# Reordering the opening phase: first weight loads and splits, the memory value projection, and a column-wise reciprocal root

A Trainium2 kernel in Tile, reviewed for correctness before it was run.

## The reference

~~~python
import jax, jax.numpy as jnp
from jax import lax
import numpy as np
D_MODEL = 1024
BATCH = 1
SEQ = 512
DEPTH = 1
CHUNK = 64
Q_BLOCK = 128
N_MEM = 256
EPS = 1e-6
GLA_HEADS = 4
GLA_DK = D_MODEL // 16
GLA_DV = D_MODEL // 8
GLA_LOWRANK = 16
GLA_TAU = 16.0
FOX_HEADS = 8
FOX_DH = D_MODEL // 16
MEM_HEADS = 4
MEM_DH = D_MODEL // 8
D_FF = 4 * D_MODEL
N_BRANCH = 3
GLA_K = GLA_HEADS * GLA_DK
GLA_V = GLA_HEADS * GLA_DV
FOX_W = FOX_HEADS * FOX_DH
MEM_W = MEM_HEADS * MEM_DH
PROJ_SIZES = (GLA_K, GLA_K, GLA_V, GLA_V, GLA_LOWRANK, FOX_W, FOX_W, FOX_W, FOX_HEADS, MEM_W, N_BRANCH * D_MODEL)
D_IN = 2 * GLA_K + 2 * GLA_V + GLA_LOWRANK + 3 * FOX_W + FOX_HEADS + MEM_W + N_BRANCH * D_MODEL
kernel_name = "hybrid_gla_fox_memory_gated_block"
def rmsnorm(x, g):
    xf = x.astype(jnp.float32)
    r = lax.rsqrt(jnp.mean(xf * xf, axis=-1, keepdims=True) + EPS)
    return (xf * r).astype(x.dtype) * g
def split_cols(t, sizes):
    offs = np.cumsum(np.array(sizes))[:-1].tolist()
    return jnp.split(t, offs, axis=-1)
def gla_chunk_causal(q, k, v, log_a):
    B, S, H, DK = q.shape
    DV = v.shape[-1]
    N = S // CHUNK
    f32 = jnp.float32
    qc = q.reshape(B, N, CHUNK, H, DK).astype(f32)
    kc = k.reshape(B, N, CHUNK, H, DK).astype(f32)
    vc = v.reshape(B, N, CHUNK, H, DV).astype(f32)
    b = jnp.cumsum(log_a.reshape(B, N, CHUNK, H, DK).astype(f32), axis=2)
    b_last = b[:, :, -1:]
    e_pos = jnp.exp(b)
    e_neg = jnp.exp(-b)
    q_pos = qc * e_pos
    a_causal = jnp.einsum('bnthd,bnshd->bnhts', q_pos, kc * e_neg)
    a_anti = jnp.einsum('bnthd,bnshd->bnhts', qc * e_neg, kc * e_pos)
    t_idx = jnp.arange(CHUNK)
    lower = t_idx[:, None] >= t_idx[None, :]
    attn = jnp.where(lower, a_causal, a_anti)
    o_intra = jnp.einsum('bnhts,bnshv->bnthv', attn, vc)
    chunk_kv = jnp.einsum('bnshd,bnshv->bnhdv', kc * jnp.exp(b_last - b), vc)
    chunk_decay = jnp.exp(b_last[:, :, 0])
    def step(state, inp):
        kv, dec = inp
        return state * dec[..., None] + kv, state
    init = jnp.zeros((B, H, DK, DV), f32)
    _, prev = lax.scan(step, init, (jnp.moveaxis(chunk_kv, 1, 0), jnp.moveaxis(chunk_decay, 1, 0)))
    prev = jnp.moveaxis(prev, 0, 1)
    o_inter = jnp.einsum('bnthd,bnhdv->bnthv', q_pos, prev)
    return (o_intra + o_inter).reshape(B, S, H, DV).astype(v.dtype)
def forgetting_attention(q, k, v, log_f):
    B, S, H, Dh = q.shape
    nb = S // Q_BLOCK
    scale = Dh ** -0.5
    F = jnp.cumsum(log_f.astype(jnp.float32), axis=1).transpose(0, 2, 1)
    kh = k.transpose(0, 2, 1, 3)
    vh = v.transpose(0, 2, 1, 3)
    qb = q.reshape(B, nb, Q_BLOCK, H, Dh).transpose(1, 0, 3, 2, 4)
    Fq = F.reshape(B, H, nb, Q_BLOCK).transpose(2, 0, 1, 3)
    k_pos = jnp.arange(S)
    def block(args):
        qi, Fi, i = args
        s = jnp.einsum('bhqd,bhkd->bhqk', qi, kh).astype(jnp.float32) * scale
        s = s + Fi[..., None] - F[:, :, None, :]
        q_pos = i * Q_BLOCK + jnp.arange(Q_BLOCK)
        mask = k_pos[None, :] <= q_pos[:, None]
        p = jax.nn.softmax(jnp.where(mask, s, -jnp.inf), axis=-1)
        return jnp.einsum('bhqk,bhkd->bhqd', p.astype(vh.dtype), vh)
    out = lax.map(block, (qb, Fq, jnp.arange(nb)))
    return out.transpose(1, 0, 3, 2, 4).reshape(B, S, H, Dh)
def memory_attention(q, mk, mv):
    scale = q.shape[-1] ** -0.5
    s = jnp.einsum('bshd,bmhd->bhsm', q, mk).astype(jnp.float32) * scale
    p = jax.nn.softmax(s, axis=-1)
    return jnp.einsum('bhsm,bmhd->bshd', p.astype(mv.dtype), mv)
def setup_inputs(seed: int = 0) -> dict:
    key = jax.random.key(seed)
    ks = jax.random.split(key, 20)
    f32 = jnp.float32
    def nrm(k, shape, fan_in):
        return jax.random.normal(k, shape, f32) * (fan_in ** -0.5)
    def gain(k, shape):
        return 1.0 + 0.02 * jax.random.normal(k, shape, f32)
    L = DEPTH
    return {
        "x": jax.random.normal(ks[0], (BATCH, SEQ, D_MODEL), f32),
        "mem": jax.random.normal(ks[1], (BATCH, N_MEM, D_MODEL), f32),
        "g_mix": gain(ks[2], (L, D_MODEL)),
        "w_in": nrm(ks[3], (L, D_MODEL, D_IN), D_MODEL),
        "w_alpha_up": nrm(ks[4], (L, GLA_LOWRANK, GLA_K), GLA_LOWRANK),
        "b_alpha": 0.02 * jax.random.normal(ks[5], (L, GLA_K), f32),
        "b_forget": jax.random.uniform(ks[6], (L, FOX_HEADS), f32, 1.0, 5.0),
        "g_gla_head": gain(ks[7], (L, GLA_HEADS, GLA_DV)),
        "g_mem": gain(ks[8], (L, D_MODEL)),
        "w_mem_kv": nrm(ks[9], (L, D_MODEL, 2 * MEM_W), D_MODEL),
        "w_gla_o": nrm(ks[10], (L, GLA_V, D_MODEL), GLA_V),
        "w_fox_o": nrm(ks[11], (L, FOX_W, D_MODEL), FOX_W),
        "w_mem_o": nrm(ks[12], (L, MEM_W, D_MODEL), MEM_W),
        "w_out": nrm(ks[13], (L, D_MODEL, D_MODEL), D_MODEL),
        "g_ffn": gain(ks[14], (L, D_MODEL)),
        "w_ff1": nrm(ks[15], (L, D_MODEL, D_FF), D_MODEL),
        "w_ff2": nrm(ks[16], (L, D_FF, D_MODEL), D_FF),
        "g_final": gain(ks[17], (D_MODEL,)),
    }
def reference(x, mem, g_mix, w_in, w_alpha_up, b_alpha, b_forget, g_gla_head, g_mem, w_mem_kv,
              w_gla_o, w_fox_o, w_mem_o, w_out, g_ffn, w_ff1, w_ff2, g_final):
    B, S, D = x.shape
    M = mem.shape[1]
    h = x
    for l in range(DEPTH):
        u = rmsnorm(h, g_mix[l])
        proj = u @ w_in[l]
        (gq, gk, gv, gg, ga, fq, fk, fv, ff, mq, gates) = split_cols(proj, PROJ_SIZES)
        log_a = jax.nn.log_sigmoid(ga @ w_alpha_up[l] + b_alpha[l]) / GLA_TAU
        o_gla = gla_chunk_causal(
            gq.reshape(B, S, GLA_HEADS, GLA_DK) * (GLA_DK ** -0.5),
            gk.reshape(B, S, GLA_HEADS, GLA_DK),
            gv.reshape(B, S, GLA_HEADS, GLA_DV),
            log_a.reshape(B, S, GLA_HEADS, GLA_DK))
        o_gla = rmsnorm(o_gla, g_gla_head[l]) * jax.nn.silu(gg.reshape(B, S, GLA_HEADS, GLA_DV))
        y_gla = o_gla.reshape(B, S, GLA_V) @ w_gla_o[l]
        log_f = jax.nn.log_sigmoid(ff + b_forget[l])
        o_fox = forgetting_attention(
            fq.reshape(B, S, FOX_HEADS, FOX_DH),
            fk.reshape(B, S, FOX_HEADS, FOX_DH),
            fv.reshape(B, S, FOX_HEADS, FOX_DH),
            log_f)
        y_fox = o_fox.reshape(B, S, FOX_W) @ w_fox_o[l]
        mkv = rmsnorm(mem, g_mem[l]) @ w_mem_kv[l]
        mk, mv = jnp.split(mkv, 2, axis=-1)
        o_mem = memory_attention(
            mq.reshape(B, S, MEM_HEADS, MEM_DH),
            mk.reshape(B, M, MEM_HEADS, MEM_DH),
            mv.reshape(B, M, MEM_HEADS, MEM_DH))
        y_mem = o_mem.reshape(B, S, MEM_W) @ w_mem_o[l]
        gt = jax.nn.sigmoid(gates.reshape(B, S, N_BRANCH, D))
        merged = gt[:, :, 0] * y_gla + gt[:, :, 1] * y_fox + gt[:, :, 2] * y_mem
        h = h + merged @ w_out[l]
        u2 = rmsnorm(h, g_ffn[l])
        h = h + jnp.square(jax.nn.relu(u2 @ w_ff1[l])) @ w_ff2[l]
    return rmsnorm(h, g_final)
_drawn_inputs = setup_inputs
def setup_inputs(seed=0):
    import zlib
    import numpy as np
    out = dict(_drawn_inputs(seed))
    spreads = {}
    factors = {'g_mix': 3.76,
     'b_alpha': 8.0,
     'g_gla_head': 23.076,
     'g_mem': 8.0,
     'g_ffn': 11.998,
     'g_final': 8.231}
    for name, (base, spread) in spreads.items():
        noise = np.random.default_rng([zlib.crc32(name.encode()), seed]).standard_normal(out[name].shape)
        drawn = base * np.exp(spread * noise) if base else spread * noise
        out[name] = __import__('jax').numpy.asarray(drawn.astype(out[name].dtype))
    for name, factor in factors.items():
        out[name] = (out[name] * factor).astype(out[name].dtype)
    return out
~~~

## The kernel before

This version passed the check below.

Parts that the change does not touch are left out, as marked.

~~~python
from contextlib import ExitStack, contextmanager
from functools import partial
from itertools import chain, islice
import concourse.bass as bass
import concourse.tile as tile
from concourse import mybir
from concourse._compat import with_exitstack
F32 = mybir.dt.float32
F32R = mybir.dt.float32r
U8 = mybir.dt.uint8
BF16 = mybir.dt.bfloat16
AF = mybir.ActivationFunctionType
ALU = mybir.AluOpType
AX = mybir.AxisListType
P = 128
D = 1024
S = 512
M = 256
KT = D // P
NT = S // P
NF = 32
EPS = 1e-6
NEG = -1e30
LINE = 128
OFF = {"gq": 0, "gk": 256, "gv": 512, "gg": 1024, "ga": 1536, "fq": 1552, "fk": 2064,
       "fv": 2576, "ff": 3088, "mq": 3096, "gate_gla": 3608, "gate_fox": 4632, "gate_mem": 5656}
def chunk_list():
    L = []
    L += [("T", "w_mem_kv", P * j) for j in range(4)]
    L += [("N", "w_mem_kv", 2 * j, 512) for j in range(4)]
    L += [("G",)]
    L += [("T", "w_in", OFF["fq"]), ("T", "w_in", OFF["fk"])]
# ... lines 33 to 52 left out
def hybrid_block(ctx, tc, chunks, wst, xT, memT, xN, cols, gffn, gfin, wup, cst, out):
    nc = tc.nc
    PSUM = bass.MemoryType.PSUM
    index = {c: i for i, c in enumerate(chunks)}
    uid = [0]
    def nm(s):
        uid[0] += 1
        return f"{s}_{uid[0]}"
    cp = ctx.enter_context(tc.tile_pool(name="const", bufs=1))
    wp = ctx.enter_context(tc.tile_pool(name="weights", bufs=3))
    pmm = ctx.enter_context(tc.tile_pool(name="pmm", bufs=4, space=PSUM))
    pa = ctx.enter_context(tc.tile_pool(name="pa", bufs=4, space=PSUM))
    dram = ctx.enter_context(tc.tile_pool(name="dram", bufs=1, space=bass.MemoryType.DRAM))
    def pool(name, side=None, bufs=1):
        return tc.tile_pool(name=name, bufs=bufs, side=side, reuse_waits="tile")
    def mmt(shape=None):
        return pmm.tile(shape or [P, 512], F32, tag="mm", name=nm("mm"))
    def at_(shape=None):
        return pa.tile(shape or [P, 512], F32, tag="a", name=nm("a"))
    def f(ap):
        return ap.bitcast(F32)
    cst_s = cp.tile([P, 6 * P], F32, name="cst_s")
    cols_s = cp.tile([P, 32], F32, name="cols_s")
    msk_s = cp.tile([P, 256], U8, name="msk_s")[:, :64]
    wup_s = cp.tile([P, 264], F32, name="wup_s")
    ident, ones, tri, tri64 = (cst_s[:, i * P:(i + 1) * P] for i in range(4))
    cmask = cst_s[:, 4 * P:5 * P]
    mhalf = cst_s[:, 5 * P + 64:6 * P]
    gmix, gmem, ghead, ones_row = cols_s[:, 0:8], cols_s[:, 8:16], cols_s[:, 16:20], cols_s[:, 20:21]
    def small(pool_, n, tag, name=None, bufs=1):
        return pool_.tile([P, LINE], F32, tag=tag, name=name or nm(tag), bufs=bufs)[:, :n]
    tsum = {(n, q): dram.tile([2 if q else 1, P, 1024], F32, name=f"T{n}_{q}") for q in range(4) for n in (1, 2, 3, 4)}
    def sum_ops():
        for q in range(4):
            for n, src, add in ((1, "11", 0), (3, "12", 0), (1, "12", 1), (3, "22", 1), (2, 1, 0), (2, "22", 1), (4, 2, 0),
                                (4, "21", 1)):
                i = index["F", q, 0 if q else 1, src] if isinstance(src, str) else None
                yield tsum[n, q], tsum[src, q] if i is None else wst[i:i + (2 if q else 1)], add
    sums = sum_ops()
    chunk_n = [0]
    def next_sum(after):
        chunk_n[0] += 1
        op = next(sums, None) if chunk_n[0] > 8 else None
        if op is not None:
            to, src, add_ = op
            if add_:
                d = nc.gpsimd.dma_start(to, src, accum_op=ALU.add, max_dma_last_dim=8192)
            else:
                d = nc.gpsimd.dma_start(to, src)
            tc.add_manual_dep(d.ins, after.name, mybir.DependencyInfo(mybir.DependencyClass.Sync, mybir.DependencyReason.DATA),
                              reason="pace")
    def load_w(key, eng=None):
        i = index[key]
        raw = wp.tile([P, 1024], F32, tag="raw", name=nm("raw"))
        (eng or nc.sync).dma_start(raw, wst[i])
        return raw
    def split_w(raw):
        hi = wp.tile([P, 1024], F32R, tag="hi", name=nm("whi"))
        lo = wp.tile([P, 1024], F32R, tag="lo", name=nm("wlo"))
        cast = nc.scalar.copy(hi, raw)
        nc.vector.tensor_tensor(lo, raw, f(hi), op=ALU.subtract)
        next_sum(cast.ins)
        return hi, lo
    def get_w(key):
        return split_w(load_w(key))
    def mm3(ps, lh, ll, rh, rl, start, stop):
        nc.tensor.matmul(ps, lh, rh, start=start, stop=False)
        nc.tensor.matmul(ps, lh, rl, start=False, stop=False)
        nc.tensor.matmul(ps, ll, rh, start=False, stop=stop)
    def gT(key, rhi, rlo, evac, n=S, mk=mmt):
        hi, lo = (t.rearrange("p (k c) -> p k c", k=KT) for t in (get_w(key) if isinstance(key[0], str) else key))
        ps = mk()
        for k in range(KT):
# ... lines 126 to 128 left out
            yield
    def gN(keys, lhs, nt, mk, evac, tail=1, get=None):
        pss = [mk() if mk else None for _ in range(nt)]
        n = len(keys)
        steps = [[j] for j in range(n - tail)] + [list(range(n - tail, n))]
        for js in steps:
            ws = {j: [t.rearrange("p (k c) -> p k c", k=2) for t in (get or get_w)(keys[j])] for j in js}
            for t in range(nt):
                pss[t] = pss[t] or mmt()
                for j in js:
                    for kk in range(2):
                        k = 2 * j + kk
                        a, b = lhs(k, slice(t * P, (t + 1) * P))
                        mm3(pss[t], a, b, ws[j][0][:, kk, :], ws[j][1][:, kk, :], k == 0, k == 2 * n - 1)
                        if k == 2 * n - 1:
# ... lines 144 to 149 left out
    def weave(steps, *gens):
        fill = chain(*gens)
        for units, *fns in steps:
            for st in fns:
                st()
            run(islice(fill, units))
        run(fill)
    def of(hi, lo):
        return lambda k, sl: (hi[:, k, sl], lo[:, k, sl])
    def split(hi, lo, src):
        nc.scalar.copy(hi, src)
        return nc.vector.tensor_tensor(lo, src, f(hi), op=ALU.subtract).ins
    @contextmanager
    def in_order():
# ... lines 164 to 168 left out
        for i in traced[start:]:
            if i.engine in (nc.scalar.engine, nc.vector.engine, nc.tensor.engine):
                if i.engine in ends:
                    tc.add_manual_dep(i, ends[i.engine].name,
                                      mybir.DependencyInfo(mybir.DependencyClass.NoSync, mybir.DependencyReason.DATA),
                                      reason="in_order")
                ends[i.engine] = i
    def sq_col(pool_, src, n, k, acc, tag):
        if k == 0:
            nc.scalar.activation(acc, src[:, 0, :], AF.Square)
        else:
            sq = pool_.tile([P, n], F32, tag=f"{tag}_sq", name=nm("sq"), bufs=3)
            nc.scalar.activation(sq, src[:, k, :], AF.Square)
            nc.vector.tensor_tensor(acc, acc, sq, op=ALU.add)
    def rms_cols(pool_, acc, n):
        ps = at_()
        for t in range(n // P):
            nc.tensor.matmul(ps[:, t:t + 1], acc[:, t * P:(t + 1) * P], ones[:, 0:1], start=True, stop=True)
        return rsqrt(pool_, ps[:, :n // P], 1.0 / D, n // P)
    def rsqrt(pool_, ss, inv, n):
        ms = pool_.tile([P, n], F32, tag="ms", name=nm("ms"), bufs=2)
        r = pool_.tile([P, n], F32, tag="rr", name=nm("rr"), bufs=2)
        nc.vector.tensor_scalar(ms, ss, inv, EPS, op0=ALU.mult, op1=ALU.add)
        nc.gpsimd.tensor_tensor(r, ms, mhalf[:, :n], op=ALU.pow)
        return r
    def bcast_rows(pool_, r, n, rb, bufs=4):
        ps = at_()
        for t in range(n // P):
            dg = pool_.tile([P, P], F32, tag="dg", name=nm("dg"), bufs=bufs)
            nc.scalar.mul(dg, ident, r[:, t:t + 1])
            nc.tensor.matmul(ps[:, t * P:(t + 1) * P], ones, dg, start=True, stop=True)
        yield
        nc.scalar.copy(rb, ps[:, :n])
# ... lines 202 to 205 left out
    uhi = up.tile([P, KT, S], F32R, tag="uhi", name="uhi")
    ulo = up.tile([P, KT, S], F32R, tag="ulo", name="ulo")
# ... lines 208 to 210 left out
    la = gp.tile([P, NT, 256], F32, name="la")
    gkT = [gp.tile([P, S], F32, name=f"gkT{j}") for j in range(2)]
    gqT = [gp.tile([P, S], F32, name=f"gqT{j}") for j in range(2)]
    both = gp.tile([P, 1024], F32R, tag="gv", name="both")
    sg = [gp.tile([P, S], F32, name=f"sg{j}") for j in range(4)]
    dct = gp.tile([P, 5 * S], F32, name="dct")
    dcs = gp.tile([P, 2 * LINE], F32, name="dcs")
    ofh = [ofp.tile([P, S], F32R, name=f"ofh{j}") for j in range(4)]
    ofl = [ofp.tile([P, S], F32R, name=f"ofl{j}") for j in range(4)]
    mkh = kvp.tile([P, 4, M], F32R, name="mkh")
    mkl = kvp.tile([P, 4, M], F32R, name="mkl")
    mvh = kvp.tile([P, 2, 512], F32R, name="mvh")
    mvl = kvp.tile([P, 2, 512], F32R, name="mvl")
    with pool("front") as fp:
        rxb = sg[3]
        xr = fp.tile([P, KT, S], F32, name="xr")
        FIRST_W = [chunks[j] for j in range(8)] + [("G",), ("T", "w_in", OFF["fq"]), ("T", "w_in", OFF["fk"])]
        raws, ready, loads = {}, {}, {}
        def first_load(i, n=1):
            late = i in (3, 4, 7, 10)
            raws[i] = (fp if late else wp).tile([P, 1024], F32, tag="lead" if late else "raw", name=nm("raw"),
                                                bufs=2 if late else 3)
            for j in range(n):
                sl = slice(j * 1024 // n, (j + 1) * 1024 // n)
                loads[i] = (nc.scalar if n > 1 and j in (1, 2) else nc.sync).dma_start(raws[i][:, sl], wst[index[FIRST_W[i]]][:, sl]).ins
                if n > 1:
                    yield
        def first_high(i, n=1, j=0):
            if i not in ready:
                ready[i] = [wp.tile([P, 1024], F32R, tag=g, name=nm(g)) for g in ("hi", "lo")]
            sl = slice(j * 1024 // n, (j + 1) * 1024 // n)
            cast = nc.scalar.copy(ready[i][0][:, sl], raws[i][:, sl])
            if i > 4:
                next_sum(cast.ins)
        def first_low(i, n=1, j=0):
            sl = slice(j * 1024 // n, (j + 1) * 1024 // n)
            nc.vector.tensor_tensor(ready[i][1][:, sl], raws[i][:, sl], f(ready[i][0][:, sl]), op=ALU.subtract)
        def first_split(i, n=1, j=0):
            first_high(i, n, j)
            first_low(i, n, j)
        def first_w(i):
            run(first_load(i))
            first_split(i)
        get_plain = get_w
        def get_first(key):
            return ready[FIRST_W.index(key)]
        get_w = get_first
        mxh = fp.tile([P, KT, M], F32R, name="mxh")
        mxl = fp.tile([P, KT, M], F32R, name="mxl")
        xacc = dct[:, :S]
        warm = fp.tile([P, 1], F32, name="warm")
        nc.vector.memset(warm, 0.0)
        wz = fp.tile([P, 512], BF16, name="wz")
        nc.gpsimd.memset(wz, 0.0)
        ps = at_()
        for _ in range(11):
            nc.tensor.matmul(ps, wz[:, :P], wz, start=True, stop=True)
        kv = {}
        def mem_in(k):
            return sg[k // 2][:, k % 2 * M:k % 2 * M + M] if k < 6 else dct[:, 4 * S + (k - 6) * M:4 * S + (k - 5) * M]
        def mk_raw(h):
            return gkT[h // 2][:, (h % 2) * M:(h % 2) * M + M]
        def mk_proj(h):
            return gT(("T", "w_mem_kv", P * h), mxh, mxl, lambda ps: kv.update({h: ps}), n=M)
        def mk_take(h):
            nc.scalar.copy(mk_raw(h), kv[h][:, :M])
        def x_squares(*ks):
            for k in ks:
                sq_col(fp, xr, S, k, xacc, "x")
        with in_order():
            nc.scalar.activation(warm, warm, AF.Exp)
            nc.scalar.dma_start(cols_s, cols)
            quarters = first_load(0, 4)
            for j in range(4):
                to = sg[j] if j < 3 else dct[:, 4 * S:5 * S]
                nc.sync.dma_start(to.rearrange("p (k t) -> p k t", k=2), memT[:, 2 * j:2 * j + 2])
                next(quarters)
            def x_load(j):
                nc.sync.dma_start(xr[:, 2 * j:2 * j + 2], xT[:, 2 * j:2 * j + 2])
            run(first_load(1), first_load(2))
            x_load(0)
            run(first_load(3))
            for j in range(1, 4):
                x_load(j)
            nc.sync.dma_start(cst_s[:, :2 * P], cst[:, :2 * P])
            nc.sync.dma_start(cst_s[:, 5 * P:], cst[:, 5 * P:])
            run(first_load(4))
            for k in range(KT):
                m = mem_in(k)
                nc.scalar.mul(mxh[:, k, :], m, gmem[:, k:k + 1])
                nc.vector.scalar_tensor_tensor(mxl[:, k, :], m, gmem[:, k:k + 1], f(mxh[:, k, :]),
                                               op0=ALU.mult, op1=ALU.subtract)
                if k % 2 == 0:
                    first_split(0, 4, k // 2)
            first_split(1, 2, 0)
            first_split(1, 2, 1)
            first_split(2)
            x_squares(0, 1)
            run(mk_proj(0))
            first_split(3)
            x_squares(2, 3)
            run(mk_proj(1))
            x_squares(4, 5, 6, 7)
            run(mk_proj(2))
            mk_take(0)
            mk_take(1)
            first_split(4)
            run(mk_proj(3))
            rx = rms_cols(fp, xacc, S)
            first_w(5)
            mk_take(2)
            mk_take(3)
            mv = gN([("N", "w_mem_kv", 2 * j, 512) for j in range(4)], of(mxh, mxl), 2, mmt,
                    lambda t, ps: kv.update({("v", t): ps}))
            for i in (6, 7):
                run(first_load(i))
            g_raw = load_w(("G",))
            for i in (9, 10):
                run(first_load(i))
            run(islice(mv, 6))
            put = bcast_rows(fp, rx, S, rxb)
            next(put)
            first_high(6)
            first_high(7)
            run(put)
            first_low(6)
            run(islice(mv, 6))
            with tc.issue_after(loads[7]):
                nc.sync.dma_start(cst_s[:, 2 * P:5 * P], cst[:, 2 * P:5 * P])
                nc.sync.dma_start(wup_s, wup)
            ends = {}
            def x_high(k):
                nc.vector.scalar_tensor_tensor(xr[:, k, :], xr[:, k, :], gmix[:, k:k + 1], rxb, op0=ALU.mult, op1=ALU.mult)
                ends[0] = nc.scalar.copy(uhi[:, k, :], xr[:, k, :]).ins
            def x_low(k):
                ends[1] = nc.vector.tensor_tensor(ulo[:, k, :], xr[:, k, :], f(uhi[:, k, :]), op=ALU.subtract).ins
            x_high(0)
            x_high(1)
            first_low(7)
            run(mv)
            x_low(0)
            raw3, w3 = (t.rearrange("p (k c) -> p k c", k=KT) for t in (g_raw, both))
            nc.scalar.copy(both, g_raw)
            low = slice(64, P)
            nc.vector.tensor_tensor(w3[:, :, low], raw3[:, :, low], f(w3[:, :, low]), op=ALU.subtract)
            first_high(9)
            x_high(2)
            x_low(1)
            first_low(9)
            x_high(3)
            x_low(2)
            first_split(10)
            for k in range(4, KT):
                x_high(k)
                x_low(k - 1)
            x_low(KT - 1)
            for t in range(2):
                nc.scalar.copy(gqT[t], kv["v", t])
        u_ends = ends[0], ends[1]
        get_w = get_plain
    def proj(c, evac, mk=mmt):
        return gT(("T", "w_in", c), uhi, ulo, evac, mk=mk)
    def gla_g(pool_, j):
        def evac(ps):
            tt = pool_.tile([P, S], F32, tag="tt", name=nm("tt"))
# ... lines 376 to 379 left out
    def v_chunks(c, evac):
        return gN([("N", "w_in", 2 * j, c) for j in range(4)], of(uhi, ulo), NT, mmt, evac)
    with pool("fox") as xp:
        gaT = dct[:, 1056:1056 + S]
# ... lines 384 to 391 left out
        lf = xp.tile([P, NT, 8], F32, name="lf")
        ab = dct[:, :1056].rearrange("p (t c) -> p t c", t=NT)
        Fc = xp.tile([P, NT, 8], F32, name="Fc")
        off = xp.tile([P, NT, 8], F32, name="off")
        abf = ab.rearrange("p t c -> p (t c)")
        nF = abf[:32, :P]
        dF = dram.tile([8, 8, P], F32, name="dF")
        SLOTS = ((0, 6), (1, 3), (2, 4), (5, None))
        def decay_logs():
# ... lines 401 to 406 left out
            nc.scalar.activation(ab, ab, AF.Exp, scale=-1.0)
            ln = nc.scalar.activation(ab, ab, AF.Ln, bias=1.0).ins
            nc.vector.tensor_tensor(lf, lf, ab[:, :, 256:], op=ALU.subtract)
            return ln, nc.vector.tensor_tensor(la, la, ab[:, :, :256], op=ALU.subtract).ins
        def decay_sums():
            ps = at_()
# ... lines 413 to 432 left out
        V = xp.tile([P, NT, 8, 64], F32, name="V")
        PT = [xp.tile([P, 1280], F32, name=f"PT{e}") for e in range(2)]
        Pts = [[xp.tile([P, P * (i + 1)], F32, name=f"P{e}{i}") for i in range(NT)] for e in range(2)]
        QK = {}
        half = [slice(64 * e, 64 * e + 64) for e in range(2)]
        def fox_pair(j):
            Q, K = QK[j] = [[xp.tile([P, S], F32R, tag=f"{a}{b}", name=nm(a), bufs=2) for b in "hl"] for a in "QK"]
# ... lines 440 to 451 left out
        def fox_rows(j):
            live["F", j] = []
            for e in range(2):
                h = 2 * j + e
                F = xp.tile([P, 8, P], F32, tag="nFb", name=nm("nFb"), bufs=4)
                nc.scalar.dma_start(F[:, :7, :], dF[h:h + 1, :7, :].to_broadcast([P, 7, P]))
                diag = F[:, 2:8, :].rearrange("p (a b) c -> p a b c", a=2)[:, :, 0:2, :]
                m = cmask.rearrange("p (a b c) -> p a b c", a=1, b=1).to_broadcast([P, 2, 2, P])
                nc.gpsimd.tensor_tensor(diag, diag, m, op=ALU.add)
                live["F", j].append(F)
            live["s", j] = [[xp.tile([P, NT], F32, tag=f"{n}{e}", name=nm(n), bufs=2) for n in ("mx", "rs", "ri")]
                            for e in range(2)]
        def fox_scores(j):
# ... lines 465 to 467 left out
            for i in range(2):
                fox_soft(j, i, [b[:, i, :] for b in low])
            for i, mk in ((2, at_), (3, mmt)):
                pss = [mk() for _ in range(2)]
                fox_part(j, i, pss)
                fox_soft(j, i, pss)
        def fox_part(j, i, pss):
            (qh, ql), (kh, kl) = QK[j]
            w = max(P * (i + 1), 256)
            sl = slice(i * P, (i + 1) * P)
            for a, (q, k) in enumerate(((qh, kh), (qh, kl), (ql, kh))):
                for e in range(2):
# ... lines 480 to 500 left out
        def fox_turns():
            last = at_([P, 2, 256])
            for e in range(2):
                Ps, pt, mk = Pts[e], PT[e], mmt if e else at_
                b0, b1 = mk(), mk()
                for i in range(NT):
# ... lines 507 to 525 left out
        def gla_q(j):
            return proj(OFF["gq"] + P * j, lambda ps: nc.scalar.mul(gqT[j], ps, 0.125))
        def gla_k(j):
            return proj(OFF["gk"] + P * j, lambda ps: nc.scalar.copy(gkT[j], ps))
        def mem_split():
            own = xp.tile([P, 4, M], F32, tag="nFb", name="memsum", bufs=4)
            acc, rmb = own[:, 0, :], own[:, 3, :]
            for k in range(KT):
                if k == 0:
                    nc.scalar.activation(acc, mem_in(0), AF.Square)
                else:
                    sq = own[:, 1 + k % 2, :]
                    nc.scalar.activation(sq, mem_in(k), AF.Square)
                    nc.vector.tensor_tensor(acc, acc, sq, op=ALU.add)
            yield
            rm = rms_cols(xp, acc, M)
            yield
            run(bcast_rows(xp, rm, M, rmb, 2))
# ... lines 544 to 553 left out
        with tc.issue_after(u_ends[0]), tc.issue_after(u_ends[1]):
            run(*lead)
            fv = v_chunks(OFF["fv"], v_evac)
            run(islice(fv, 4))
            z_end = decay_logs()
            run(islice(fv, 10))
            nc.vector.tensor_copy(msk_s, cst_s[:, 5 * P:5 * P + 64])
        decay_sums()
        mem = mem_split()
        with tc.issue_after(z_end[0]), tc.issue_after(z_end[1]):
            next(mem)
        run(islice(fv, 4))
        decay_rows()
        next(mem)
        run(fv)
        pair = fox_pair(1)
        run(islice(pair, 6))
        run(mem)
        run(pair)
# ... lines 573 to 584 left out
    keep.tile([P, 112], F32, name="edge_pad")
    Y = keep.tile([P, NT, D], F32, name="Y")
    mst = ExitStack()
    omp = mst.enter_context(pool("omem", side="right"))
    om = omp.tile([P, KT, S], F32R, tag="om", name="om")
    def y_out(wo, lhs, to):
        for c in range(2):
            yield from gN([("N", wo, 2 * j, 512 * c) for j in range(2)], lhs, NT, mmt,
                          lambda t, ps, c=c: nc.scalar.copy(to[:, t, 512 * c:512 * c + 512], ps))
    gs = {}
    NC = 8
# ... lines 596 to 613 left out
    with pool("mematt") as ap:
        sc = float(P) ** -0.5
        st = {}
        def mem_q(h):
            def evac(ps):
                st["q", h] = [ap.tile([P, S], F32R, tag=g, name=nm(g), bufs=2) for g in ("qh", "ql")]
                split(*st["q", h], ps)
            return proj(OFF["mq"] + P * h, evac, at_)
        def mem_scores(h):
            qh, ql = st["q", h]
            mx = ap.tile([P, NT], F32, tag="mx", name=nm("mx"), bufs=2)
            rs = ap.tile([P, NT], F32, tag="rs", name=nm("rs"), bufs=2)
            ri = ap.tile([P, NT], F32, tag="ri", name=nm("ri"), bufs=2)
            if h == 0:
                ap.tile([P, LINE - 48], F32, name="stat_pad")
            Pm = st["p", h] = ap.tile([P, NT, M], F32, tag="Pm", name=nm("Pm"), bufs=2)
            for g in range(2):
                ps = at_([P, 2, M])
                for i in range(2):
                    sl = slice((2 * g + i) * P, (2 * g + i + 1) * P)
                    mm3(ps[:, i, :], qh[:, sl], ql[:, sl], mkh[:, h, :], mkl[:, h, :], True, True)
                m2 = mx[:, 2 * g:2 * g + 2]
# ... lines 636 to 644 left out
        def mem_turn(h):
            Pm = st["p", h]
            ph, pl = st["t", h] = [ap.tile([P, 2, S], F32R, tag=g, name=nm(g), bufs=1) for g in ("ph", "pl")]
# ... lines 648 to 652 left out
        def mem_values(h):
            ph, pl = st["t", h]
            po = at_()
            for m in range(2):
                sl = slice(h * P, (h + 1) * P)
                mm3(po, mvh[:, m, sl], mvl[:, m, sl], ph[:, m, :], pl[:, m, :], m == 0, m == 1)
            split(om[:, h, :], om[:, 4 + h, :], po)
        run(mem_q(0))
        steps = []
        for h in range(6):
            for units, fn, i in ((3, mem_values, h - 2), (2 if h < 4 else 6, mem_turn, h - 1),
                                 (0, lambda i: run(mem_q(i)), h + 1), (5 if h else 8, mem_scores, h)):
                if 0 <= i < 4:
                    steps.append((units, partial(fn, i), *([partial(decays, (dct, dcs), 0)] if fn is mem_turn and i == 1 else [])))
        fox_o = [(ofh[k], ofl[k]) for k in range(4)]
        y_fox = y_out("w_fox_o", lambda k, sl: tuple(x[:, sl] for x in fox_o[k]), Y)
        gv = gp.tile([P, NT, 512], F32, tag="gv", name="gv")
        gvg = v_chunks(OFF["gv"], lambda t, ps: nc.scalar.copy(gv[:, t, :], ps))
        weave(steps, y_fox, islice(gvg, 16))
    kvst.close()
    ofst.close()
    ogp = mst.enter_context(pool("ogla", side="right"))
    og = ogp.tile([P, KT, S], F32R, name="og")
    ymp = mst.enter_context(pool("ymem", side="right"))
    YM = ymp.tile([P, NT, D], F32, tag="ym", name="YM")
    with pool("gla") as lp:
        half = [slice(64 * e, 64 * e + 64) for e in range(2)]
        dct1 = lp.tile([P, 5 * S], F32, name="dct1")
        dcs1 = lp.tile([P, 2 * LINE], F32, name="dcs1")
# ... lines 682 to 684 left out
        def key_turn(j):
# ... lines 686 to 689 left out
            gs["k", j] = lp.tile([P, NT, P], F32, name=f"kdT{j}")
            nc.scalar.copy(gs["k", j], pk)
        def states(j):
            dec, kdT = gs["d", j][0], gs["k", j]
            prev = gs["s", j] = lp.tile([P, NC, P], F32, name=f"prev{j}")
# ... lines 695 to 705 left out
        def gla_scores(j):
            at = gs["a", j] = lp.tile([P, 2, NT, 64], F32, name=f"at{j}")
            ps = [at_([P, 2, NT, 64]) for _ in range(2)]
            for m, (kk, qq) in enumerate(gs["d", j][2]):
                for t in range(NT):
                    for o in range(2):
                        sl = slice(t * P + 64 * o, t * P + 64 * o + 64)
                        for e in range(2):
                            nc.tensor.matmul(ps[e][half[o], m, t, :], kk[half[e], sl], qq[half[e], sl], start=True, stop=True)
# ... lines 715 to 718 left out
        def gla_intra(j):
# ... lines 720 to 727 left out
            for po in pos:
                nc.scalar.copy(lp.tile([P, NT, 1], F32, tag="seen", name=nm("seen"), bufs=2), po[:, :, 0:1])
        def gla_values(j):
# ... lines 731 to 735 left out
            for e in range(2):
                h, po = 2 * j + e, pos[e]
                sq = part(e, 2).rearrange("p (t c) -> p t c", t=NT)
                ss = lp.tile([P, NT], F32, tag="ss", name=nm("ss"), bufs=2)
                nc.scalar.activation(sq, po, AF.Square)
                nc.vector.tensor_reduce(ss, sq, axis=AX.X, op=ALU.add)
                r = rsqrt(lp, ss, 1.0 / P, NT)
                on = gs["o", h] = part(j, 3 + e).rearrange("p (t c) -> p t c", t=NT)
                for t in range(NT):
# ... lines 745 to 760 left out
        steps = [(9, partial(decays, (dct1, dcs1), 1), partial(key_turn, 0), partial(gla_scores, 0)),
                 (9, partial(key_turn, 1), partial(gla_scores, 1)), call(6, states, 0, 1), call(4, gla_intra, 0, 1),
                 call(14, gla_values, 0, 1), call(6, gla_turn, *range(4))]
        weave(steps, gvg, y_out("w_mem_o", lambda k, sl: (om[:, k, sl], om[:, 4 + k, sl]), YM))
    gst.close()
    lent = mst.enter_context(pool("lent", side="right"))
    def lend(tag, shape=(P, 1024), dt=F32R):
        return lent.tile(list(shape), dt, tag=tag, name=nm(tag), bufs={"D": 3, "L": 1}[tag])
# ... lines 769 to 772 left out
    with pool("gates") as tp:
        sh, sl_ = (tp.tile([P, 3, 4, 256], F32R, name=n) for n in ("sh", "sl"))
        B11, B12 = ([tp.tile([P, 1024], F32, name=f"g{n}{i}") for i in range(2)] for n in ("11", "12"))
        X, G = ([tp.tile([P, S], F32, name=f"{n}{t}") for t in range(2)] for n in "XG")
        GATES = ("gate_fox", "gate_mem", "gate_gla")
        YG = omp.tile([P, NT, D], F32, tag="om", name="YG")
        ys = (Y, YM, YG)
        held, marks = {}, {}
        def block(g, b, i):
            kh, ch = (int(x) - 1 for x in b)
            return wst[index["N", "w_in", 4 * kh + 2 * i, OFF[GATES[g]] + 512 * ch]]
        def fresh(g, b, to):
            for i in range(2):
                nc.sync.dma_start(to[i], block(g, b, i))
        def own(x, i, j):
            return x[:, 4 * j:4 * j + 4, 256 * i:256 * i + 256]
# ... lines 789 to 791 left out
        def u_sum(n):
            def low(x, y):
                to = full("L")
                nc.gpsimd.tensor_tensor(to, f(own(ulo, *x)), f(own(ulo, *y)), op=ALU.subtract)
                return to
            def op(to, x, y, o):
# ... lines 798 to 814 left out
        SLOT = {7: 0, 6: 1, 3: 2}
        U = {1: (0, 0), 2: (0, 1), 5: (1, 0), 4: (1, 1)}
        def lhs_of(n):
            return [own(x, *U[n]) if n in U else y[:, SLOT[n]] for x, y in ((uhi, sh), (ulo, sl_))]
        def halves(raw):
            hi, lo = (wp.tile([P, 1024], F32R, tag=g, name=nm(g)) for g in ("hi", "lo"))
            split(hi, lo, raw)
            return [x.rearrange("p (k c) -> p k c", k=2) for x in (hi, lo)]
        def factor(g, n, i):
            if n in (2, 3):
                raw = wp.tile([P, 1024], F32, tag="raw", name=nm("raw"))
                marks["load", g, n, i] = nc.sync.dma_start(raw, block(g, {2: "21", 3: "22"}[n], i)).ins
                return halves(raw)
            to, x = {1: (B11, None), 7: (B12, "22"), 5: (B11, "12"), 6: (B12, "11"), 4: (B12, "21")}[n]
            if x is not None:
                nc.gpsimd.dma_start(to[i], block(g, x, i), accum_op=ALU.add)
            return halves(to[i])
        def gating(g, t, c, th, src=None):
            marks["tanh", g, t, c] = nc.scalar.activation(th, th if src is None else src, AF.Tanh, scale=0.5).ins
            y, to = (x[:, t, 512 * c:512 * c + 512] for x in (ys[g], Y))
            if g == 0:
# ... lines 836 to 839 left out
        def gate_evac(g, n, t, ps):
# ... lines 841 to 845 left out
            th = tp.tile([P, S], F32, tag="th", name=nm("th"), bufs=3)
# ... lines 847 to 859 left out
        def gate(g):
            for n in (1, 2, 7, 5, 6, 3, 4):
                if n in (2, 4):
                    ps = held[{2: 1, 4: 7}[n]]
                else:
                    ps = held[n] = [(at_ if n in (7, 5) else mmt)() for _ in range(2)]
                lh, ll = lhs_of(n)
                for i in range(2):
                    wh, wl = factor(g, n, i)
                    if i == 1 and g < 2 and n in (5, 4):
                        fresh(g + 1, *{5: ("11", B11), 4: ("12", B12)}[n])
                    for t in range(2):
                        for kk in range(2):
                            k = 2 * i + kk
                            st = slice(t * P, t * P + P)
                            a, b = lh[:, k, st], ll[:, k, st]
                            go = k == 0 and n not in (2, 4)
                            w = dict(skip_group_check=True)
                            nc.tensor.matmul(ps[t], a, wh[:, kk, :], start=go, stop=False, **w)
# ... lines 879 to 893 left out
        weave([(8,), (8, partial(u_sum, 7)), (8, partial(u_sum, 5)), (6, partial(u_sum, 6)), (2, partial(u_sum, 3))],
              y_out("w_gla_o", lambda k, sl: (og[:, k, sl], og[:, 4 + k, sl]), YG))
        run(first, gate(1))
        ml = ymp.tile([P, KT, S], F32R, tag="ym", name="ml")
        last = gate(2)
        run(islice(last, 43))
        turn(0, 0)
        run(islice(last, 2))
        turn(1, 0)
        run(last)
# ... lines 904 to 906 left out
    hN = [hp.tile([P, D], F32, name=f"h{t}") for t in range(NT)]
    hss = small(hp, 2 * NT, "hss").rearrange("p (t c) -> p t c", c=2)
    gf = hp.tile([P, D], F32, tag="gf", name="gf")
    nc.sync.dma_start(gf, gffn)
    def sumsq(sq, src, t, c, n):
        nc.scalar.activation(sq, src[:, 512 * c:512 * c + 512], AF.Square, scale=D ** -0.5, accum_out=hss[:, t, n:n + 1])
    def rms_tile(pool_, t):
        ms = pool_.tile([P, 1], F32, tag="ms", name=nm("ms"), bufs=2)
        r = pool_.tile([P, 1], F32, tag="rr", name=nm("rr"), bufs=2)
        nc.vector.tensor_scalar(ms, hss[:, t, 1:2], hss[:, t, 0:1], EPS, op0=ALU.add, op1=ALU.add)
        nc.gpsimd.tensor_tensor(r, ms, mhalf[:, :1], op=ALU.pow)
        return r
    u2 = [up.tile([P, 4, 4, 256], F32R, tag=g, name=n) for g, n in (("uhi", "u2h"), ("ulo", "u2l"))]
    with pool("outp") as op_:
        mh = og
        for t in range(NT):
            nc.sync.dma_start(hN[t], xN[t * P:(t + 1) * P, :])
        b11, b12 = ([Y[:, 2 * n + i, :] for i in range(2)] for n in range(2))
        plain = {(0, 0): b11[0], (0, 1): b11[1], (1, 0): b12[0], (1, 1): b12[1]}
        def res_evac(c):
            def go(t, ps):
                cs = slice(512 * c, 512 * c + 512)
                nc.vector.tensor_tensor(hN[t][:, cs], hN[t][:, cs], ps, op=ALU.add)
                sumsq(op_.tile([P, 512], F32, tag="hsq", name=nm("hsq"), bufs=2), hN[t], t, c, c)
                if c == 1:
                    r = rms_tile(op_, t)
                    un[t] = op_.tile([P, D], F32, tag="un", name=nm("un"), bufs=2)
                    for g in range(2):
                        gs_ = slice(512 * g, 512 * g + 512)
                        nc.vector.scalar_tensor_tensor(un[t][:, gs_], hN[t][:, gs_], r, gf[:, gs_], op0=ALU.mult, op1=ALU.mult)
            return go
        un = {}
        TURNS = {3: (2, 1), 5: (3, 1), 11: (0, 1), 13: (1, 1), 19: (2, 0), 21: (3, 0)}
        def own_w(key):
            hi, lo = (op_.tile([P, 1024], F32R, tag=g, name=nm(g), bufs=2) for g in ("fhi", "flo"))
# ... lines 942 to 995 left out
    FIRST = (1, 2, 5, 6, 3, 7, 4)
    SECOND = (1, 2, 5, 3, 6, 7, 4)
    mst.close()
    with pool("ff") as yp:
        ev, od = ([yp.tile([P, 2, 512], F32, name=f"{n}{i}") for i in range(2)] for n in ("ev", "od"))
        s1 = [yp.tile([P, 512], F32, name=f"s1{i}") for i in range(2)]
        ch, cl = ([yp.tile([P, 4, 512], F32R, name=f"{n}{i}") for i in range(2)] for n in ("ch", "cl"))
        R6, R7 = ([yp.tile([P, 512], F32, name=f"R{n}{t}") for t in range(2)] for n in (6, 7))
        u2s = [yp.tile([P, 3, 4, 256], F32R, name=n) for n in ("u2sh", "u2sl")]
        NQ = 4
        held.clear()
        assert next(sums, None) is None
        def scratch():
            return yp.tile([P, S], F32, tag="sq", name=nm("sq"), bufs=2)
# ... lines 1010 to 1013 left out
        def split_b(raw):
            hi, lo = (wp.tile([P, 1024], F32R, tag=g, name=nm(g)) for g in ("hi", "lo"))
# ... lines 1016 to 1018 left out
        def ring(src):
            load_n[0] += 1
            raw = (yp if load_n[0] % 4 == 0 else wp).tile([P, 1024], F32, tag="raw", name=nm("raw"))
# ... lines 1022 to 1110 left out
        def evac(q, n, t, ps):
# ... lines 1112 to 1124 left out
            if n in (6, 7) and not last:
                R = (R6 if n == 6 else R7)[t]
# ... lines 1127 to 1134 left out
        LEFT = {1: 0, 2: 1, 5: 2, 6: 3, 3: 0, 7: 1, 4: 2}
# ... lines 1136 to 1172 left out
        def last_blocks():
# ... lines 1174 to 1191 left out
            def times(to, x, c):
                nc.vector.tensor_tensor(to, x, g_[c], op=ALU.mult)
            def give(t, c, x, eng=nc.sync):
                eng.dma_start(out[t * P:(t + 1) * P, 512 * c:512 * c + 512], x)
            with in_order():
# ... lines 1197 to 1218 left out
                for t in range(2):
                    E, G = R6[t], s1[t]
# ... lines 1221 to 1252 left out
                fin = [yp.tile([P, S], F32, name=nm("fin")) for _ in range(2)]
# ... lines 1254 to 1280 left out
        for q in range(1, NQ):
            first_product(q, 0)
            load_blocks(q)
            if q == NQ - 1:
                gl = hp.tile([P, D], F32, tag="gf", name="gl")
# ... lines 1286 to 1292 left out
def layout(inputs):
    import numpy as np
    W = {n: np.asarray(inputs[n])[0] for n in ("w_in", "w_mem_kv", "w_gla_o", "w_fox_o", "w_mem_o", "w_out", "w_ff1", "w_ff2")}
# ... lines 1296 to 1353 left out
def build(chunks, arrays):
    import concourse.bacc as bacc
    nc = bacc.Bacc("TRN2", target_bir_lowering=False, num_devices=1)
    args = [nc.dram_tensor(f"in_{n}_dram", a.shape, mybir.dt.from_np(a.dtype), kind="ExternalInput").ap()
            for n, a in arrays.items()]
    out = nc.dram_tensor("out_0_dram", (S, D), F32, kind="ExternalOutput").ap()
# ... lines 1360 to 1370 left out
~~~

## The change

The change shortens the kernel's opening. Three of the four quarters of the first weight chunk now go out on the scalar queue, and chunk 4 is loaded and split earlier. The memory value projection begins before the row norm of x is formed, so the tensor engine has work while the squares finish. The reciprocal root of x's norm is computed one column at a time, so that the row broadcast can start on its first column early, and one more warm-up matmul is added.

~~~diff
--- before.py
+++ after.py
@@ -179,18 +179,20 @@
         else:
             sq = pool_.tile([P, n], F32, tag=f"{tag}_sq", name=nm("sq"), bufs=3)
             nc.scalar.activation(sq, src[:, k, :], AF.Square)
             nc.vector.tensor_tensor(acc, acc, sq, op=ALU.add)
-    def rms_cols(pool_, acc, n):
+    def rms_cols(pool_, acc, n, parts=1):
         ps = at_()
         for t in range(n // P):
             nc.tensor.matmul(ps[:, t:t + 1], acc[:, t * P:(t + 1) * P], ones[:, 0:1], start=True, stop=True)
-        return rsqrt(pool_, ps[:, :n // P], 1.0 / D, n // P)
-    def rsqrt(pool_, ss, inv, n):
+        return rsqrt(pool_, ps[:, :n // P], 1.0 / D, n // P, parts)
+    def rsqrt(pool_, ss, inv, n, parts=1):
         ms = pool_.tile([P, n], F32, tag="ms", name=nm("ms"), bufs=2)
         r = pool_.tile([P, n], F32, tag="rr", name=nm("rr"), bufs=2)
         nc.vector.tensor_scalar(ms, ss, inv, EPS, op0=ALU.mult, op1=ALU.add)
-        nc.gpsimd.tensor_tensor(r, ms, mhalf[:, :n], op=ALU.pow)
+        for j in range(parts):
+            sl = slice(j * n // parts, (j + 1) * n // parts)
+            nc.gpsimd.tensor_tensor(r[:, sl], ms[:, sl], mhalf[:, sl], op=ALU.pow)
         return r
     def bcast_rows(pool_, r, n, rb, bufs=4):
         ps = at_()
         for t in range(n // P):
@@ -231,9 +233,9 @@
             raws[i] = (fp if late else wp).tile([P, 1024], F32, tag="lead" if late else "raw", name=nm("raw"),
                                                 bufs=2 if late else 3)
             for j in range(n):
                 sl = slice(j * 1024 // n, (j + 1) * 1024 // n)
-                loads[i] = (nc.scalar if n > 1 and j in (1, 2) else nc.sync).dma_start(raws[i][:, sl], wst[index[FIRST_W[i]]][:, sl]).ins
+                loads[i] = (nc.scalar if n > 1 and j < 3 else nc.sync).dma_start(raws[i][:, sl], wst[index[FIRST_W[i]]][:, sl]).ins
                 if n > 1:
                     yield
         def first_high(i, n=1, j=0):
             if i not in ready:
@@ -262,9 +264,9 @@
         nc.vector.memset(warm, 0.0)
         wz = fp.tile([P, 512], BF16, name="wz")
         nc.gpsimd.memset(wz, 0.0)
         ps = at_()
-        for _ in range(11):
+        for _ in range(12):
             nc.tensor.matmul(ps, wz[:, :P], wz, start=True, stop=True)
         kv = {}
         def mem_in(k):
             return sg[k // 2][:, k % 2 * M:k % 2 * M + M] if k < 6 else dct[:, 4 * S + (k - 6) * M:4 * S + (k - 5) * M]
@@ -289,13 +291,14 @@
                 nc.sync.dma_start(xr[:, 2 * j:2 * j + 2], xT[:, 2 * j:2 * j + 2])
             run(first_load(1), first_load(2))
             x_load(0)
             run(first_load(3))
-            for j in range(1, 4):
-                x_load(j)
+            x_load(1)
+            x_load(2)
+            run(first_load(4))
+            x_load(3)
             nc.sync.dma_start(cst_s[:, :2 * P], cst[:, :2 * P])
             nc.sync.dma_start(cst_s[:, 5 * P:], cst[:, 5 * P:])
-            run(first_load(4))
             for k in range(KT):
                 m = mem_in(k)
                 nc.scalar.mul(mxh[:, k, :], m, gmem[:, k:k + 1])
                 nc.vector.scalar_tensor_tensor(mxl[:, k, :], m, gmem[:, k:k + 1], f(mxh[:, k, :]),
@@ -309,33 +312,35 @@
             run(mk_proj(0))
             first_split(3)
             x_squares(2, 3)
             run(mk_proj(1))
-            x_squares(4, 5, 6, 7)
+            x_squares(4, 5)
+            first_split(4)
+            x_squares(6, 7)
             run(mk_proj(2))
             mk_take(0)
             mk_take(1)
-            first_split(4)
             run(mk_proj(3))
-            rx = rms_cols(fp, xacc, S)
-            first_w(5)
+            run(first_load(5))
+            mv = gN([("N", "w_mem_kv", 2 * j, 512) for j in range(4)], of(mxh, mxl), 2, mmt,
+                    lambda t, ps: kv.update({("v", t): ps}))
+            run(islice(mv, 3))
+            first_split(5)
+            rx = rms_cols(fp, xacc, S, 4)
             mk_take(2)
             mk_take(3)
-            mv = gN([("N", "w_mem_kv", 2 * j, 512) for j in range(4)], of(mxh, mxl), 2, mmt,
-                    lambda t, ps: kv.update({("v", t): ps}))
             for i in (6, 7):
                 run(first_load(i))
             g_raw = load_w(("G",))
             for i in (9, 10):
                 run(first_load(i))
-            run(islice(mv, 6))
+            run(islice(mv, 5))
+            first_split(6)
             put = bcast_rows(fp, rx, S, rxb)
             next(put)
-            first_high(6)
             first_high(7)
             run(put)
-            first_low(6)
-            run(islice(mv, 6))
+            run(islice(mv, 4))
             with tc.issue_after(loads[7]):
                 nc.sync.dma_start(cst_s[:, 2 * P:5 * P], cst[:, 2 * P:5 * P])
                 nc.sync.dma_start(wup_s, wup)
             ends = {}
~~~

## The check

The check is the build for the chip, then a run in the instruction-level simulator with its race detector on. The run must end, and the outputs must be finite and agree with the reference within bounds. The ways it can end:

A. it passes
B. a data race: two accesses to the same memory (SBUF, PSUM or DRAM) that nothing orders, a PSUM bank conflict among them
C. a semaphore race: a wait that different increments can meet, or an increment or clear that is not ordered with a wait and can change what the wait sees
D. deadlock or hang: instructions wait on each other for ever, whether the build finds the cycle, the simulator stops, or the run times out
E. NaN or inf turns up in an output or on the way
F. wrong values: finite, but they differ from the reference by more than the check allows
G. a read of memory that was never written or still holds another tile's data, or an access out of bounds
H. the build refuses the kernel: no space, an operand or instruction that the hardware rules do not allow, or a check of the builder such as low-precision accumulation
I. the chip stops the program with an error

## The review, before the run

The main risk is slot order, because ACT, DVE and PE are pinned to program order by `in_order()`. Each first write is therefore safe if it follows, in that order, the last use of the slot's earlier tile.

**`hi`/`lo`, three slots.**
- Chunks 0, 1 and 2 fill the slots.
- Chunk 3 follows `run(mk_proj(0))`.
- Chunk 4 now comes before `mk_proj(2)`. It needs chunk 1's slot, and `run(mk_proj(1))` is already emitted.
- Chunk 5 follows `mk_proj(2)`, and chunk 6 follows `mk_proj(3)`.
- Chunk 7 needs chunk 4's slot, and all units of mv's first step come first.
- Chunks 9 and 10 need mv steps 2 and 3 finished.

**Units of `mv`.** The yield of `gN` lies in omitted lines. The earlier 6+6+rest split worked only if each (t, kk) pair yields once. Fewer yields would have asked for `ready[6]` before it existed. That gives 16 units, four per weight chunk.
- The new cuts fall at 3, 8, 12 and 16.
- Units 1–3 use chunk 4, which `first_split(4)` has fully written.
- Units 4–8 finish chunk 4 and use all of chunk 5. `first_split(5)` precedes them.
- Units 9–12 use chunk 6, split in both halves by `first_split(6)`.
- Units 13–16 come after the unchanged `first_low(7)`.
- No missing key in `ready` and no unwritten low half arises. Chunk 7's slot is free at unit 4, and `first_high(7)` comes after unit 8.

**`raw` and `lead`.**
- The `raw` order stays 0, 1, 2, 5, 6, G, 9. Chunk 9 waits for `first_split(5)`, emitted earlier.
- The `lead` order stays 3, 4, 7, 10. Chunk 7 waits for split 3 and chunk 10 for split 4.
- The sync queue meets no wait that depends on a later sync transfer.

**PSUM.**
- The four `mm` banks hold `kv[0..3]`. mv's two tiles are now created before `mk_take(2)` and `mk_take(3)`, but after `mk_take(0)` and `mk_take(1)`, so two banks are free. Live demand is exactly four.
- `rms_cols` now runs inside mv's open accumulation groups, but it writes an `at_()` bank. Its `start=True` clears has-written bits only in its own bank (the Trainium skill, "PSUM — Partial Sum Buffer"), so mv's partial sums survive.
- The `a` tiles are warm-up, norm and broadcast, three of four.

**`rsqrt` with parts.**
- With n=4 and parts=4 the slices are 0:1, 1:2, 2:3 and 3:4, covering `r` completely. With parts=1 the slice is 0:n, as before.
- `mhalf` has 64 columns, so every slice is inside it.
- The four GpSimd ops write disjoint columns and read `ms`, written by VectorE, and `mhalf`. The ACT read `r[:, t:t+1]` depends on its own column's write.

**`first_load(0, 4)`.** The four `next(quarters)` calls still issue all four quarters to disjoint column ranges. `loads[7]` has n=1 and stays on sync, so the `issue_after` anchor is unchanged.

**x path.** `x_load(3)` moves after load 4. `x_squares(6, 7)` depends on it through `xr`. All eight squares precede `rms_cols`, and `xr` is overwritten only in `x_high`. `rxb` is `sg[3]`, which `mem_in` never uses.

**`next_sum`.** The casts for 5, 6, 7, 9 and 10 still each call it once in the same order, so pacing and the final `assert next(sums, None) is None` are unaffected.

**Numerics.** The operations and their accumulation order are unchanged. The twelfth warm-up product is never read.

The place that deserves the least trust is the interleaving of `islice(mv, 3)` and `islice(mv, 5)` with splits 5 to 7 under three `hi` slots and four `mm` banks. It closes with nothing to spare, but it closes.

A 92%, B 2%, C 1%, D 2%, E 0.5%, F 0.5%, G 1%, H 1%, I 0%.

Forecast: A

## The result

The version passed the check. It also gave the right result on a Trainium2 chip.

## An earlier try

An earlier version of this change read memory that it had not written, or went out of bounds:

~~~text
RuntimeError: Attempt to read data for sbuf tensor lo_49_419 (id: 80) accessed memory that's potentially conflicting with
  - lo_23_284 (line 242, id: 60)
~~~

From that version to this one:

~~~diff
--- before.py
+++ after.py
@@ -333,19 +333,19 @@
             g_raw = load_w(("G",))
             for i in (9, 10):
                 run(first_load(i))
             run(islice(mv, 5))
             first_split(6)
             put = bcast_rows(fp, rx, S, rxb)
             next(put)
             first_high(7)
             run(put)
-            run(islice(mv, 6))
+            run(islice(mv, 4))
             with tc.issue_after(loads[7]):
                 nc.sync.dma_start(cst_s[:, 2 * P:5 * P], cst[:, 2 * P:5 * P])
                 nc.sync.dma_start(wup_s, wup)
             ends = {}
             def x_high(k):
                 nc.vector.scalar_tensor_tensor(xr[:, k, :], xr[:, k, :], gmix[:, k:k + 1], rxb, op0=ALU.mult, op1=ALU.mult)
                 ends[0] = nc.scalar.copy(uhi[:, k, :], xr[:, k, :]).ins
             def x_low(k):
                 ends[1] = nc.vector.tensor_tensor(ulo[:, k, :], xr[:, k, :], f(uhi[:, k, :]), op=ALU.subtract).ins
~~~

## Which parts matter

Each of these was run through the same check:

- the change without its part at lines 187 to 192 (from `return rsqrt(pool_, ps[:, :n // P], 1.0 / D, n // P)`) of the kernel before: passed the check
- the change without its part at lines 235 to 235 (from `loads[i] = (nc.scalar if n > 1 and j in (1, 2) else nc.sync).dma_start`) of the kernel before: passed the check

## Why

**The cut points of `mv` decide this change.** `gN` hands over units of PE work, and `islice` decides how many are emitted before each split. The change cuts after 3, 8 and 12 units, and `run(mv)` emits the rest. The final cut comes after both halves of chunk 6 and before `first_low(7)`.

The earlier try shows how tight this is. With `run(islice(mv, 6))` the third cut fell at 3 + 5 + 6 = 14 units. After two constant loads come `x_high(0)`, `x_high(1)` and only then `first_low(7)`. Units beyond the twelfth therefore multiplied by chunk 7's low half before anything had written it.

The tile numbers agree. Count the `nm` calls in code order:

- The warm-up bank takes 1 and the raws of chunks 0–4 take 2–6.
- Splits 0–2 take 7–12, the square scratch 13, and `mk_proj(0)` 14.
- Split 3 takes 15–16, squares 17–18, `mk_proj(1)` 19, squares 20–21, and split 4 takes `hi` 22 and `lo` 23.
- Two squares, two projections, the raw of chunk 5 and mv's two banks take 24–30.
- Split 5 takes 31–32, the norm 33–35, five raws 36–40, and split 6 takes 41–42.
- The broadcast takes 43–47, so `first_high(7)` creates `hi` 48 and `lo` 49.

So `lo_49_419` is chunk 7's low half. `lo_23_284` is chunk 4's, which held the same slot: with three slots the order is 0, 1, 2, 3, 4, 5, 6, 7, and 4 and 7 share one. The read had no writer to wait for and met the earlier tile's bytes.

The two runs also fix the units per chunk. Fourteen units reached chunk 7, so three chunks hold at most thirteen. Twelve did not, so they hold at least twelve. With equal chunks that is four each.

**Slots of `hi` and `lo`.** Each new split follows the last reader of the tile it replaces. `first_split(4)` follows `run(mk_proj(1))`, split 5 follows `mk_proj(2)`, and split 6 follows `mk_proj(3)`. `first_high(7)` follows unit 8, past chunk 4's four units. Placing split 4 before `mk_proj(1)` would ask for a slot whose reader is still to come (not run).

**Banks of tag `mm`.** mv opens two banks while `kv[2]` and `kv[3]` are unread. `mk_take(0)` and `mk_take(1)` stand before it, so exactly four are live. Taking those two later than mv would demand six of four (not run).

**The norm inside open groups.** `rms_cols` now issues `start=True` products between units of mv. They go to an `at_()` bank, so mv's accumulation is not reset.

**Column-wise root.** With n = 4 and `parts=4` the slices cover `r` exactly, and each is ordered after the write of `ms`. The run without this part also passed, so the pass does not rest on it. The same holds for the first quarter (`j == 0`), which the change moves to the scalar queue.

**What is not settled.** No run shows whether any part saves time. No run isolates the reordered loads, the moved splits or the extra warm-up product. The omitted lines of `in_order` and the yield of `gN` are known only through their effects.

## On a chip

This version was also run on a Trainium2 chip and gave the right result there, so the values on the chip are not in doubt for that run. One run does not show that every timing is covered, and nothing shown gives the time taken on the chip.

## The review in hindsight

The forecast was right, and the step that decided it was the count of mv's units: "The new cuts fall at 3, 8, 12 and 16", set against `first_split(6)` and "the unchanged `first_low(7)`". The earlier try failed at that very place, two units later. The place the review trusted least was close by: the first two cuts against splits 5 to 7, without naming the third cut.

One argument was weaker than it looked. The review inferred four units per chunk because "Fewer yields would have asked for `ready[6]` before it existed". That alone rules out one or two yields per chunk, but not three and not more than four. Three would have made the twelve units of the kernel before reach chunk 7 ahead of `first_low(7)`, and that kernel passed. The earlier try gives the upper bound: fourteen units did reach chunk 7.

## What to carry to other kernels

When work is emitted from a generator in counted pieces, recount every cut after any piece changes, because a later cut shifts by whatever an earlier one gained or lost. Put the total at each cut beside the writes that the units up to that cut need, both the high half and the low half. A tile that has been created need not be written yet: here two units too many read a low half whose slot still belonged to an earlier chunk.
